# A change to a kernel

A Trainium2 kernel in raw Bass. Each change is traced through the code before it is run; then its result is given, and at the end why.

## The inputs

From the reference program:

~~~python
D_MODEL = 1024
BATCH = 1
SEQ = 1024
DEPTH = 2
CHUNK = 64
HEAD_DIM = 64
A_Q_HEADS = 8
A_KV_HEADS = 2
A_WINDOW = 128
A_WINDOW_CHUNKS = A_WINDOW // CHUNK
B_HEADS = 8
SB_BLOCK = 128
C_HEADS = 16
C_LEFT_CHUNKS = 8
C_REL_CLIP = 256
C_REL_SIZE = (CHUNK - 1) + C_REL_CLIP + 1
T5_BUCKETS = 32
T5_MAX_DIST = 128
N_GROUPS = 4
EXPERTS_PER_GROUP = 8
N_EXPERTS = N_GROUPS * EXPERTS_PER_GROUP
D_EXPERT = 512
MOE_TOP_K = 2
MOE_BLOCK = 128
DEEPNORM_ALPHA = (2 * DEPTH) ** 0.25
DEEPNORM_BETA = (8 * DEPTH) ** -0.25
LN_EPS = 1e-5
NEG_INF = -1e30
N_EVEN = (DEPTH + 1) // 2
N_ODD = DEPTH // 2
A_Q_W = A_Q_HEADS * HEAD_DIM
A_KV_W = A_KV_HEADS * HEAD_DIM
B_W = B_HEADS * HEAD_DIM
AB_SPLIT_SIZES = (A_Q_W, A_KV_W, A_KV_W, B_W, B_W, B_W)
AB_IN = sum(AB_SPLIT_SIZES)
AB_OUT = A_Q_W + B_W
C_W = C_HEADS * HEAD_DIM
kernel_name = "hybrid_swa_stickbreak_chunkattn_hmoe"
_drawn_inputs = setup_inputs
def setup_inputs(seed: int = 0) -> dict:
    key = jax.random.key(seed)
    ks = jax.random.split(key, 18)
    f32 = jnp.float32
    nrm = lambda k, shape, sc: jax.random.normal(k, shape, f32) * sc
    return {
        "x": nrm(ks[0], (BATCH, SEQ, D_MODEL), 1.0),
        "ab_w_in": nrm(ks[1], (N_EVEN, D_MODEL, AB_IN), D_MODEL ** -0.5),
        "ab_w_out": nrm(ks[2], (N_EVEN, AB_OUT, D_MODEL), AB_OUT ** -0.5 * DEEPNORM_BETA),
        "ab_sinks": nrm(ks[3], (N_EVEN, A_Q_HEADS), 0.5),
        "t5_bias": nrm(ks[4], (T5_BUCKETS, A_Q_HEADS), 0.5),
        "c_w_in": nrm(ks[5], (N_ODD, D_MODEL, 3 * C_W), D_MODEL ** -0.5),
        "c_w_out": nrm(ks[6], (N_ODD, C_W, D_MODEL), C_W ** -0.5 * DEEPNORM_BETA),
        "c_rel_bias": nrm(ks[7], (N_ODD, C_HEADS, C_REL_SIZE), 0.5),
        "ln_gain": 1.0 + nrm(ks[8], (DEPTH, 2, D_MODEL), 0.02),
        "ln_bias": nrm(ks[9], (DEPTH, 2, D_MODEL), 0.02),
        "moe_w_group": nrm(ks[10], (DEPTH, D_MODEL, N_GROUPS), D_MODEL ** -0.5),
        "moe_b_group": nrm(ks[11], (DEPTH, N_GROUPS), 0.01),
        "moe_w_router": nrm(ks[12], (DEPTH, N_GROUPS, D_MODEL, EXPERTS_PER_GROUP), D_MODEL ** -0.5),
        "moe_b_router": nrm(ks[13], (DEPTH, N_GROUPS, EXPERTS_PER_GROUP), 0.01),
        "moe_w_gate": nrm(ks[14], (DEPTH, N_EXPERTS, D_MODEL, D_EXPERT), D_MODEL ** -0.5),
        "moe_w_up": nrm(ks[15], (DEPTH, N_EXPERTS, D_MODEL, D_EXPERT), D_MODEL ** -0.5),
        "moe_w_down": nrm(ks[16], (DEPTH, N_EXPERTS, D_EXPERT, D_MODEL), D_EXPERT ** -0.5 * DEEPNORM_BETA),
    }
def setup_inputs(seed=0):
    import zlib
    import numpy as np
    out = dict(_drawn_inputs(seed))
    spreads = {}
    factors = {'ab_sinks': 25.416,
     'c_rel_bias': 2.957,
     'moe_b_group': 17.033,
     'moe_b_router': 7.258,
     't5_bias': 2.956}
    for name, (base, spread) in spreads.items():
        noise = np.random.default_rng([zlib.crc32(name.encode()), seed]).standard_normal(out[name].shape)
        drawn = base * np.exp(spread * noise) if base else spread * noise
        out[name] = jnp.asarray(drawn.astype(out[name].dtype))
    for name, factor in factors.items():
        out[name] = (out[name] * factor).astype(out[name].dtype)
    return out
~~~

## The kernel

This version passes the check below. Parts that the changes do not touch are left out, as marked.

~~~python
import math
from contextlib import ExitStack
import numpy as np
import concourse.bass as bass
import concourse.mybir as mybir
F32 = mybir.dt.float32
F32R = mybir.dt.float32r
BF16 = mybir.dt.bfloat16
I32 = mybir.dt.int32
ALU = mybir.AluOpType
ACT = mybir.ActivationFunctionType
AX = mybir.AxisListType
P = 128
SEQ = 1024
D = 1024
TILES = SEQ // P
CH = D // P
# ... lines 18 to 34 left out
AT_X_HI, AT_X_LO, AT_ROWS, AT_WORK = 0, 32, 64, 96
# ... lines 36 to 66 left out
class Layer:
    def __init__(self, pairs, first, fills):
        self.pairs = pairs
        self.steps = TILES * len(pairs)
        self.jobs = [Job(m, pairs[n]) for m, n in first]
        self.first = len(first)
        self.fills = []
        for f in fills:
            self.fills.append(list(range(len(self.jobs), len(self.jobs) + len(f))))
            self.jobs += [Job(m, pairs[n]) for m, n in f]
        self.index = {(j.m, j.pair.n): i for i, j in enumerate(self.jobs)}
        self.slot = [i if i < 3 else 0 for i in range(len(self.jobs))]
        first = range(self.first)
        halves = [(i, g) for g in range(2) for i in first]
        halves += [(i, g) for i in range(self.first, len(self.jobs)) for g in range(2)]
        self.nth = {half: n for n, half in enumerate(halves)}
        self.nth_split = {}
        for i, g in halves:
            if self.jobs[i].m != V:
# ... lines 86 to 88 left out
        for i, j in enumerate(self.jobs):
# ... lines 90 to 92 left out
        for pair, jobs in zip(pairs, self.fills):
            todo = [(i, g, part) for i in jobs for g in range(2) for part in range(2)]
# ... lines 95 to 100 left out
        for s in range(self.steps):
# ... lines 102 to 145 left out
def build(nc, x, ab_w_in, ab_w_out, ab_sinks, t5_bias, c_w_in, c_w_out, c_rel_bias, ln_gain, ln_bias,
          moe_w_group, moe_b_group, moe_w_router, moe_b_router, moe_w_gate, moe_w_up, moe_w_down, out):
    ctx = ExitStack()
    with ctx:
        def sb(name, shape, dt=F32):
            return ctx.enter_context(nc.sbuf_tensor(name, shape, dt))
        x1_dram = nc.dram_tensor("x1_rows", [SEQ, D], F32).ap()
        x2_dram = nc.dram_tensor("x2_rows", [SEQ, D], F32).ap()
        o_dram = nc.dram_tensor("expert_rows", [PAIRS, D], F32).ap()
# ... lines 155 to 169 left out
        plan = sb("plan", [P, EXTRA + 2], I32)
# ... lines 171 to 181 left out
        def place(kb, elements, dt=F32):
            names[0] += 1
            assert kb * 1024 + elements * (2 if dt == BF16 else 4) <= ARENA_KB * 1024
            return nc.alloc_sbuf_tensor_at(f"arena_{names[0]}", [P, elements], dt, offset=arena0 + int(kb * 1024))[:]
        class Pen:
            def __init__(self, kb):
                self.kb = kb
            def __call__(self, elements, dt=F32):
                a = place(self.kb, elements, dt)
                self.kb += (elements + 7) // 8 * 8 / KB
                return a
        x_hi = place(AT_X_HI, CH * SEQ, F32R).rearrange("p (c t) -> p c t", c=CH)
        x_lo = place(AT_X_LO, CH * SEQ, F32R).rearrange("p (c t) -> p c t", c=CH)
        rows_all = place(AT_ROWS, TILES * D).rearrange("p (t d) -> p t d", t=TILES)
        line_c = place(AT_WORK + 52, LINE_C)
        line_a = place(AT_WORK + 56, LINE_A)
        phase_sems = []
        def sems(*names):
            made = [nc.alloc_semaphore(n) for n in names]
            phase_sems.extend(made)
            return made
# ... lines 203 to 216 left out
        w_raw = [place(AT_WORK + 4 * m, CH * P) for m in range(3)]
# ... lines 218 to 222 left out
        def fetch_job(eng, layer, i):
            slot = LAYERS[layer].slot[i]
            for c0, w, at in LAYERS[layer].jobs[i].cols:
# ... lines 226 to 228 left out
        first_w_hi = [place(AT_WORK + 89 + 8 * i, CH * P, F32R) for i in range(2)]
        first_w_lo = [place(AT_WORK + 93 + 8 * i, CH * P, F32R) for i in range(2)]
        first_raw = [place(kb, CH * P) for kb in (AT_WORK + 93, AT_WORK + 101, 8)]
        def raw_of(layer, i):
            return first_raw[i] if layer == 1 and i < 3 else w_raw[LAYERS[layer].slot[i]]
        y_chunks = [place(AT_ROWS + 4 * n, SEQ) for n in range(CH)]
        def y_of(layer, n):
            return w_raw[0] if layer == 0 and n == CH - 1 else y_chunks[n]
        out_slots = [place(AT_WORK + 89 + 4 * i, D) for i in range(4)] + w_raw[1:3]
        out_slots += out_slots[0:2]
        out_in = lasting_sems(*[f"out_in{c}" for c in range(CH)])
        out_landed = [[(32 if c < 4 else 16) + 16 * layer for c in range(CH)] for layer in range(2)]
        def fetch_out(sp, layer, c):
            if layer == 0 and c < 4:
                for h in range(2):
                    r0 = c * DH + 256 * h
                    sp.dma_start(out_slots[c][DH * h:DH * (h + 1), :], w_out_of[0][r0:r0 + DH, :]
                                 ).then_inc(out_in[c], 16)
            else:
                sp.dma_start(out_slots[c], w_out_of[layer][c * P:(c + 1) * P, :]).then_inc(out_in[c], 16)
# ... lines 249 to 252 left out
        def split_hi(act, tile, src):
            return act.copy(tile, src)
        def split_lo(eng, tile, src, high):
            return eng.tensor_tensor(tile, src, high.bitcast(F32), ALU.subtract)
# ... lines 257 to 263 left out
        class Load:
            def __init__(self):
                pen = Pen(AT_WORK + 44)
# ... lines 267 to 269 left out
                consts_made, = sems("consts_made")
                tab_in, line_ready, ident_ready, turned, hi_kept, lo_kept, sink_in = sems(
# ... lines 272 to 307 left out
                def scalar(act, split_w, keep_half, first_split):
                    def keep_tile(t):
                        for g in (2 * t, 2 * t + 1):
                            act.wait_ge(turned, g + 1)
                            split_hi(act, cols_of(x_hi, g % 2, g // 2), by_chunk(g % 4)).then_inc(hi_kept, 1)
# ... lines 313 to 331 left out
                def vector(dve, split_w, keep_half):
                    def keep_tile(t):
                        for g in (2 * t, 2 * t + 1):
                            dve.wait_ge(hi_kept, g + 1)
                            split_lo(dve, cols_of(x_lo, g % 2, g // 2), by_chunk(g % 4),
                                     cols_of(x_hi, g % 2, g // 2)).then_inc(lo_kept, 1)
# ... lines 338 to 359 left out
                def tensor(pe, project):
                    def turn_tile(t):
                        pe.wait_ge(x_in[t], 16)
                        for g in (2 * t, 2 * t + 1):
                            if g >= 4:
                                pe.wait_ge(lo_kept, g - 3)
                            transpose_group(pe, bank(g % 4), rows_all[:, g // 2, :], 4 * (g % 2), 4, CH
                                            ).then_inc(turned, 1)
                    def first_halves(i):
                        for part in range(2):
                            project(i, 0, part)
                    pe.wait_ge(ident_ready, 2)
                    for t in range(5):
                        turn_tile(t)
                    first_halves(0)
                    turn_tile(5)
                    first_halves(1)
                    turn_tile(6)
                    first_halves(2)
                    turn_tile(7)
# ... lines 380 to 385 stand in the diff
            n_soft = sum(pair.soft for pair in plan.pairs)
            has_b = n_soft < len(plan.pairs)
            soft_steps = n_soft * TILES
            width, ahead = (256, 1) if n_a else (640, 0)
            WK = AT_WORK
            w_hi = first_w_hi + [place(WK + 32, CH * P, F32R)]
            w_lo = first_w_lo + [place(WK + 40, CH * P, F32R)]
            def w_slot(i):
                return i if i < plan.first else i % 2
            pen = Pen(WK + 12)
            q_hi, q_lo = [pen(SEQ, F32R) for _ in range(2)], [pen(SEQ, F32R) for _ in range(2)]
            k_hi, k_lo = [pen(SEQ, F32R) for _ in range(2)], [pen(SEQ, F32R) for _ in range(2)]
            v_r = [pen(SEQ) for _ in range(2)]
            assert pen.kb == WK + 52
            small = place(WK + 105, 64)
            v_t = place(WK + 4, SEQ)
            if has_b:
                keep = [pen(SEQ) for _ in range(2)]
                left = [[pen(SEQ) for _ in range(2)]]
                probs_t = [[pen(SEQ) for _ in range(2)] for _ in range(2)]
                left.append([pen(SEQ), place(AT_ROWS + 28, SEQ)])
                floor = place(WK + 8, SEQ)
                assert pen.kb <= WK + 89
                pen = Pen(WK + 60)
                biased = [pen(width + 8) for _ in range(2)]
                probs_a = [[pen(width + 8) for _ in range(2)] for _ in range(2)]
                assert pen.kb <= WK + 68
                pen = Pen(WK + 84.25)
                bias = [[pen(width) for _ in range(2)] for _ in range(2)]
                assert pen.kb <= WK + 89
            else:
                bias = [[pen(width) for _ in range(2)] for _ in range(2)]
                biased = [pen(width) for _ in range(2)]
                probs_a = [[pen(width) for _ in range(2)] for _ in range(2)]
                probs_t = [[pen(width) for _ in range(2)] for _ in range(2)]
                assert pen.kb <= WK + 89
            low = [[small[:, 2 * par + h:2 * par + h + 1] for h in range(2)] for par in range(2)]
            rowsum = [[small[:, 4 + 2 * par + h:5 + 2 * par + h] for h in range(2)] for par in range(2)]
            recip = [[small[:, 8 + 2 * par + h:9 + 2 * par + h] for h in range(2)] for par in range(2)]
            less_sinks = small[:, 16:24]
            last_values = [small[:, 24 + TILES * b:24 + TILES * (b + 1)] for b in range(2)]
# ... lines 427 to 437 stand in the diff
            t_ready, t_copied = (t_ready0, t_ready1), (t_copied0, t_copied1)
            bias_in = (bias_in0, bias_in1)
            B_TURN, B_PROJ, B_OUT = 4, 6, 7
            def need(eng, sem, n):
                if n > 0:
                    eng.wait_ge(sem, n)
            def probs_of(s, h):
                pair, t = plan.at(s)
                if pair.soft:
                    return probs_a[s % 2][h][:, ahead:]
                return left[s % 2][h][:, SEQ - pair.blocks[t] * P:]
            def b_of(pair):
                return pair.n % 2
            def score_pieces(pair, t, h):
                nk = pair.blocks[t] * P
                first = nk if nk <= BANK else nk // 2
                start = 2 * h * BANK + (0 if nk <= BANK else BANK - first)
                return start, [(a, first) for a in range(0, nk, first)]
            def score_cols(pair, t, h):
# ... lines 457 to 466 left out
            def _(sp):
# ... lines 468 to 486 left out
                sp.wait_ge(proj_done, 2 * len(plan.jobs))
# ... lines 488 to 490 left out
            def _(pe):
                def project(i, g, part):
                    steps = ((w_hi[w_slot(i)], x_hi), (w_hi[w_slot(i)], x_lo), (w_lo[w_slot(i)], x_hi))
                    for a in range(12 * part, 12 * part + 12):
# ... lines 495 to 503 left out
                        w, xs = steps[k]
                        mm = pe.matmul(job_bank(i, g), w[:, c * P:(c + 1) * P], xs[:, c, half_cols(g)],
                                       start=(a == 0), stop=(a == 23))
                    if part == 1:
                        mm.then_inc(proj_done, 1)
                def scores(s):
# ... lines 510 to 524 left out
                    for h in range(2):
                        done[h].then_inc(s_ready[h], 1)
# ... lines 527 to 544 left out
                def apply(s):
                    pair, t = plan.at(s)
                    if t % 4 == 0:
                        need(pe, y_kept, s // 4)
# ... lines 549 to 563 left out
                for s in range(plan.steps):
# ... lines 565 to 568 left out
                    if s + 1 < plan.steps:
# ... lines 570 to 580 left out
                    ahead_of_high = high(pair, t) and s + 1 < plan.steps and not plan.pieces[s][1]
# ... lines 582 to 588 left out
                apply(plan.steps - 1)
# ... lines 590 to 595 left out
            def free_for(eng, i):
                job = plan.jobs[i]
                n = job.pair.n
                if job.m == Q:
                    for h in range(2):
                        need(eng, s_ready[h], TILES * (n - 1))
                elif job.m == K and plan.before(n) is not None:
                    for h in range(2):
                        eng.wait_ge(s_ready[h], TILES * (plan.before(n) + 1))
            @block.scalar
            def _(act):
                def split_w(i):
                    act.wait_ge(raw_in[plan.slot[i]], raw_before[layer][plan.slot[i]] + plan.landed[i])
                    if i >= plan.first:
                        act.wait_ge(proj_done, plan.nth[i - 2, 1] + 1)
                    act.copy(w_hi[w_slot(i)], raw_of(layer, i)).then_inc(hi_ready, 1)
                def keep_half(i, g):
                    job = plan.jobs[i]
                    b, kv = job.pair.n % 2, job.pair.kv
                    cols = half_cols(g)
                    if job.m != V:
                        act.wait_ge(proj_done, plan.nth[i, g] + 1)
# ... lines 618 to 622 left out
                    if g == 1 and i != plan.first - 1 and plan.first <= i + 2 < len(plan.jobs):
# ... lines 624 to 639 left out
                def sigmoid(s, h):
                    pair, t = plan.at(s)
                    act.wait_ge(s_ready[h], s + 1)
# ... lines 643 to 654 left out
                lead.scalar(act, split_w, keep_half, lambda: act.wait_ge(lo_ready, 3 - lead.early))
                act.activation(small[:, 12:13], ident[:, 0:1], ACT.Exp)
                for i in range(plan.first):
                    keep_half(i, 1)
                begin(0)
                split_w(plan.first + 1)
                for s in range(plan.steps):
                    pair, t = plan.at(s)
                    if s + 1 < plan.steps:
                        begin(s + 1)
                    for i, g in plan.halves_ended(s, 0):
                        keep_half(i, g)
                    for h in range(2):
                        keep_turned(act, act.copy, s, h, "low")
                    if "values" in plan.group[s]:
                        for h in range(2):
                            keep_values(s, h)
                    if high(pair, t) and not pair.soft:
                        for h in range(2):
# ... lines 674 to 679 stand in the diff
                def split_w(i):
                    dve.wait_ge(hi_ready, i + 1 - lead.early)
                    split_lo(dve, w_lo[w_slot(i)], raw_of(layer, i), w_hi[w_slot(i)]).then_inc(lo_ready, 1)
                def keep_half(i, g):
                    job = plan.jobs[i]
                    b, kv = job.pair.n % 2, job.pair.kv
                    cols = half_cols(g)
                    if job.m == V:
                        dve.wait_ge(proj_done, plan.nth[i, g] + 1)
                    else:
                        dve.wait_ge(hi_kept, plan.nth_split[i, g] + 1)
                    if job.m == Q:
                        dve.scalar_tensor_tensor(out=q_lo[b][:, cols], in0=job_bank(i, g), scalar=DH ** -0.5,
                                                 in1=q_hi[b][:, cols].bitcast(F32), op0=ALU.mult, op1=ALU.subtract
                                                 ).then_inc(proj_kept, 1)
                    elif job.m == K:
                        split_lo(dve, k_lo[kv][:, cols], job_bank(i, g), k_hi[kv][:, cols]).then_inc(proj_kept, 1)
                    else:
                        old = [n for m, n in plan.index if m == V and n < job.pair.n]
# ... lines 699 to 705 left out
                    if g == 1 and i != plan.first - 1 and plan.first <= i + 2 < len(plan.jobs):
# ... lines 707 to 715 left out
                def lower(s, h):
                    pair, t = plan.at(s)
                    nk = pair.blocks[t] * P
                    dve.wait_ge(s_ready[h], s + 1)
# ... lines 720 to 755 left out
                def keep_y(s):
                    pair, t = plan.at(s)
                    dve.wait_ge(o_ready, s + 1)
                    y = y_of(layer, pair.n)
                    if pair.soft:
                        dve.tensor_copy(y[:, half_cols(t // 4)], bank(B_OUT)).then_inc(y_kept, 1)
                    else:
# ... lines 763 to 766 left out
                        ins.then_inc(y_kept, 1)
# ... lines 768 to 775 left out
                    dve.wait_ge(lead.sink_in, 16)
                    chain.link(dve.tensor_scalar(less_sinks, sinks[:], -1.0, None, ALU.mult))
                for i in range(plan.first):
                    keep_half(i, 1)
                begin(0)
                if plan.at(0)[0].soft:
                    scale(0)
                split_w(plan.first + 1)
                for s in range(plan.steps):
                    pair, t = plan.at(s)
                    if s + 1 < plan.steps:
                        begin(s + 1)
                    for i, g in plan.halves_ended(s, 0):
                        keep_half(i, g)
                    if s + 1 < plan.steps and plan.at(s + 1)[0].soft:
                        scale(s + 1)
                    if high(pair, t) and pair.soft:
                        for h in range(2):
                            keep_turned(dve, dve.tensor_copy, s, h, "high")
                    for i, g in plan.halves_ended(s, 1):
# ... lines 796 to 801 stand in the diff
                lead.gpsimd(pool)
                chain = Chain(pool, pool_seq)
                for n in range(n_soft):
                    pool.wait_ge(bias_in[n % 2], 32 * (n // 2 + 1))
                    first = CHUNK if n_a else 0
                    for h in range(2):
                        if first:
                            pool.memset(bias[n % 2][h][0:CHUNK, width - first:width], NEG)
                        pool.memset(bias[n % 2][h][0:CHUNK, 0:CHUNK], NEG)
                        ins = pool.memset(bias[n % 2][h][CHUNK:P, width - first - CHUNK:width], NEG)
                    ins.then_inc(bias_ready, 1)
                if has_b:
                    pool.wait_ge(lo_ready, 3)
                    pool.wait_ge(bias_ready, n_soft)
                    chain.link(pool.memset(floor, 0.0))
                    pool.affine_select(out=floor[:, SEQ - P:SEQ], in_=floor[:, SEQ - P:SEQ],
                                       compare_op=ALU.is_gt, fill=1.0, base=0,
                                       pattern=[[-1, P]], channel_multiplier=1).then_inc(consts_ready, 1)
        def norm_begin(dve, rows, t, chain, var_ready):
            st = stats[:, t % 4, :]
            dve.bn_stats(st[:, 0:6], rows[:, 0:BANK])
            chain.link(dve.bn_stats(st[:, 6:12], rows[:, BANK:D]))
            chain.link(dve.bn_aggr(st[:, 12:14], st[:, 0:12]))
            dve.tensor_scalar(st[:, 14:15], st[:, 13:14], LN_EPS, None, ALU.add).then_inc(var_ready, 1)
        def norm_root(act, t, var_ready, root_ready):
            st = stats[:, t % 4, :]
            act.wait_ge(var_ready, t + 1)
            act.activation(st[:, 15:16], st[:, 14:15], ACT.Sqrt).then_inc(root_ready, 1)
        def norm_scale(dve, t, chain, root_ready, scale_ready):
            st = stats[:, t % 4, :]
            dve.wait_ge(root_ready, t + 1)
            chain.link(dve.reciprocal(st[:, 16:17], st[:, 15:16]))
            dve.tensor_scalar(st[:, 17:18], st[:, 12:13], st[:, 16:17], -1.0, ALU.mult, ALU.mult
                              ).then_inc(scale_ready, 1)
        def norm_apply(act, rows, t, nth, scale_ready, normed):
            st = stats[:, t % 4, :]
            act.wait_ge(scale_ready, nth + 1)
            act.activation(rows, rows, ACT.Identity, bias=st[:, 17:18], scale=st[:, 16:17]).then_inc(normed, 1)
        def norm_gain(eng, rows, gain, t, normed, gained):
            eng.wait_ge(normed, t + 1)
            eng.tensor_tensor(rows, rows, gain, ALU.mult).then_inc(gained, 1)
# ... lines 843 to 849 stand in the diff
                n = f"_m{layer}"
                w_hi = place(AT_W_HI, CH * D, F32R).rearrange("p (c n) -> p c n", c=CH)
                w_lo = place(AT_W_LO, CH * D, F32R).rearrange("p (c n) -> p c n", c=CH)
                x_t = place(AT_WORK, D)
                gain_bias = place(AT_WORK + 4, 2 * D).rearrange("p (k n) -> p k n", k=2)
                (x_in, par_in, gain_in, yh_kept, yl_kept, wh_ready, wl_ready, mix_ready, added, var_ready, root_ready,
                 normed, x_turned, x_kept, x1_first, x1_out, log_ready, log_kept, chain_sem, chosen_sent, rank_ready, ones_sent,
                 list_done, lists_ready, sent, exp_done, counted, weighed,
                 route_scaled) = sems(
                     *[s + n for s in (
                         "x_in", "par_in", "gain_in", "yh_kept", "yl_kept", "wh_ready", "wl_ready", "mix_ready", "added",
                         "var_ready", "root_ready", "normed", "x_turned", "x_kept", "x1_first", "x1_out", "log_ready",
                         "log_kept", "chain", "chosen_sent", "rank_ready", "ones_sent", "list_done", "lists_ready",
                         "sent", "exp_done", "counted", "weighed", "route_scaled")])
                self.x1_first, self.x1_out = x1_first, x1_out
                self.lists_ready, self.weighed = lists_ready, weighed
                x_src = x[0] if layer == 0 else x2_dram
                N_PAR = 9
                T, G, E = TILES, GROUPS, EXPERTS
                most = 2 * max(len(group) for group in ROUTE_GROUPS)
                pen = Pen(AT_ROUTE)
                gmax, gkey, m1, m2, gap, gate, near = [pen(T) for _ in range(7)]
                gexp = pen(T * G).rearrange("p (t g) -> p t g", t=T)
                gcand, gneg = [pen(most // 2 * G).rearrange("p (t g) -> p t g", g=G) for _ in range(2)]
                sel, cand = [pen(most // 2 * E).rearrange("p (t e) -> p t e", e=E) for _ in range(2)]
# ... lines 875 to 887 left out
                one = place(AT_CHOICE, ENTRIES * E, BF16).rearrange("p (f e) -> p f e", f=ENTRIES)
                rank = place(AT_CHOICE + 1, ENTRIES)
                count_row = place(AT_CHOICE + 1.25, E)
# ... lines 891 to 894 left out
                ended = place(44, EXTRA * E).rearrange("p (j e) -> p j e", j=EXTRA)
# ... lines 896 to 902 left out
                    return bank(B_LIST if g == 0 else g - 1)
                def sync(sp):
                    for c in (4, 5):
                        fetch_out(sp, layer, c)
                    sp.dma_start(w_route[:, :, 0:G],
                                 moe_w_group[layer].rearrange("(p c) g -> p c g", c=CH)).then_inc(par_in, 16)
                    for g in range(G):
                        a = G + g * PER_GROUP
                        sp.dma_start(w_route[:, :, a:a + PER_GROUP],
                                     moe_w_router[layer, g].rearrange("(p c) e -> p c e", c=CH)).then_inc(par_in, 16)
                    sp.dma_start(b_route[:, 0:G],
                                 moe_b_group[layer:layer + 1, :].to_broadcast([P, G])).then_inc(par_in, 16)
                    sp.dma_start(b_route[:, G:],
                                 moe_b_router[layer:layer + 1].rearrange("o g e -> o (g e)").to_broadcast([P, E])
                                 ).then_inc(par_in, 16)
                    for cols, src in ((gain_cols, ln_gain), (bias_cols, ln_bias)):
                        sp.dma_start(cols, src[layer, 0:1, :].rearrange("o (p c) -> (o p) c", c=CH)
                                     ).then_inc(par_in, 16)
                    for c in (6, 7):
# ... lines 922 to 928 stand in the diff
                        sp.dma_start(gain_bias[:, k, :], src[layer, 0:1, :].to_broadcast([P, D])
                                     ).then_inc(gain_in, 16)
                    sp.wait_ge(wl_ready, CH)
                    moe.fetch(sp, 0, 0)
                    for t in range(T):
                        if t == T - 1:
                            sp.wait_ge(mix_ready, T)
                            moe.fetch(sp, 0, 1)
                        sp.wait_ge(normed, t + 1)
                        sp.dma_start(x1_dram[t * P:(t + 1) * P, :], rows_all[:, t, :]
                                     ).then_inc(x1_first if t < T // 2 else x1_out, 16)
                    moe.fetch(sp, 0, 2)
                def keep_at_work(pe, b, n):
                    for _ in range(n):
                        pe.matmul(bank(b)[:, 0:P], ident[:], ident[:], start=True, stop=True)
                def tensor(pe):
                    def sum_route():
                        pe.wait_ge(route_scaled, 1)
                        pe.matmul(bank(B_LOG)[:, 0:2 * (G + E)], ones, route_sums, start=True, stop=True
# ... lines 948 to 975 left out
                            f = ENTRY[g] + i
                            pe.wait_ge(ones_sent, f + 1)
                            mm = pe.matmul(bank(B_LIST)[:, 0:E], at_slot[:, i, :], at_block[:, i, :],
                                           start=(f == 0), stop=(f == ENTRIES - 1), skip_group_check=True)
                        mm.then_inc(list_done, 1)
                    def product(t, half, c, k, **more):
                        ys, w = ((x_hi, w_hi), (x_lo, w_hi), (x_hi, w_lo))[k]
                        return pe.matmul(bank(2 * (t % 2) + half), ys[:, c, t * P:(t + 1) * P],
                                         w[:, c, half * BANK:(half + 1) * BANK],
                                         start=(k == 0 and c == 0), stop=(k == 2 and c == CH - 1), **more)
                    def quarter(t, q):
                        half = q // 2
                        for a in range(12 * (q % 2), 12 * (q % 2) + 12):
                            mm = product(t, half, a % CH, a // CH)
                        return mm
                    def first_products(c, k, t):
                        for half in range(2):
                            mm = product(t, half, c, k, skip_group_check=True)
                        if k == 2 and c == CH - 1:
# ... lines 995 to 1010 stand in the diff
                            first_products(CH - 1, k, t)
                    for t in range(2, T):
                        pe.wait_ge(added, t - 1)
                        quarter(t, 0)
                        if t == 2:
                            sum_route()
                        router(0 if t == 2 else t - 1)
                        if t == T - 1:
                            ranks(1)
                        quarter(t, 1)
                        if t == 5:
                            ranks(0)
                        route_logits(0 if t == 2 else t - 1)
                        if t == 2:
                            router(1)
                        quarter(t, 2)
                        if t == 2:
                            route_logits(1)
                        if t == 6:
# ... lines 1030 to 1033 left out
                    ranks(2)
                    keep_at_work(pe, 0, 5)
                    router(T - 1)
                    keep_at_work(pe, 0, 3)
                    route_logits(T - 1)
                    lists(2)
                    keep_at_work(pe, 0, 11)
                    ranks(3)
                    pe.wait_ge(chosen_sent, len(ROUTE_GROUPS) + 1)
                    pe.matmul(bank(B_COUNT)[:, 0:E], ones_bf[:], so_far[:, T, :], start=True, stop=True
                              ).then_inc(counted, 1)
                    keep_at_work(pe, 0, 3)
                    lists(3)
                    keep_at_work(pe, 0, 10)
                    pe.wait_ge(lists_ready, FIRST)
                def list_extras(pe):
                    for f in range(ENTRIES):
                        pe.wait_ge(sent, MARKS)
                        mm = pe.matmul(bank(B_EXTRA)[:, 0:EXTRA], at_slot_x[:, f, :], at_block_x[:, f, :],
                                       start=(f == 0), stop=(f == ENTRIES - 1))
# ... lines 1054 to 1062 stand in the diff
                        for half in range(2):
                            act.wait_ge(x_turned, 2 * t + half + 1)
                            act.copy(x_t[:, half * BANK:(half + 1) * BANK], bank(B_TURN + half)).then_inc(x_kept, 1)
                    for t in range(T - 1):
                        norm_root(act, t, var_ready, root_ready)
                        keep_turned(t)
                    act.wait_ge(mix_ready, T)
                    split_gate(0)
                    keep_turned(T - 1)
                    norm_root(act, T - 1, var_ready, root_ready)
                    split_gate(1)
                def exponentials(act):
                    act.wait_ge(sent, EXPS)
                    act.activation(gexp, gexp, ACT.Exp)
                    act.activation(gap, gap, ACT.Exp).then_inc(exp_done, 1)
                dve_links = [0]
                def vector(dve):
# ... lines 1080 to 1088 stand in the diff
                        dve.wait_ge(mix_ready, t + 1)
                        if t == 0:
                            dve.wait_ge(x_in, 16 * T)
                        dve.scalar_tensor_tensor(out=rows, in0=rows, scalar=ALPHA, in1=bank(2 * (t % 2), 2),
                                                 op0=ALU.mult, op1=ALU.add).then_inc(added, 1)
                    def begin_norm(t):
                        dve.wait_ge(added, t + 1)
                        norm_begin(dve, rows_all[:, t, :], t, chain, var_ready)
                        if t == 0:
                            dve.wait_ge(gain_in, 32)
                    def norm_gained(t):
                        rows, st = rows_all[:, t, :], stats[:, t % 4, :]
                        dve.wait_ge(x_turned, 2 * (t + 1))
                        return dve.scalar_tensor_tensor(out=rows, in0=rows, scalar=st[:, 12:13],
                                                        in1=gain_bias[:, 0, :], op0=ALU.subtract, op1=ALU.mult)
                    def norm_factor(t):
                        st = stats[:, t % 4, :]
                        dve.wait_ge(root_ready, t + 1)
                        L(dve.reciprocal(st[:, 16:17], st[:, 15:16]))
                    def norm_ended(t):
# ... lines 1109 to 1331 left out
        ln_pars = place(176, 2 * D).rearrange("p (k n) -> p k n", k=2)
        ln_in = lasting_sems("ln_in")[0]
        class Moe:
            def __init__(self, layer):
# ... lines 1336 to 1343 left out
                self.sems = [nc.alloc_semaphore(s + self.n) for s in names]
                self.extra_sems = [nc.alloc_semaphore(s + self.n) for s in extra_names]
                self.raw = [place(AT_GATE, SLOT_W), place(0, SLOT_W), place(16, SLOT_W)]
                self.w_hi = [place(32 + 16 * w, SLOT_W, F32R) for w in range(3)]
                self.w_lo = [place(112 - 16 * w, SLOT_W, F32R) for w in range(3)]
                self.x_raw = [place(112 - 16 * w, SLOT_W) for w in range(3)]
# ... lines 1350 to 1352 left out
            def prime(self, pool):
                prime(pool, self.sems + self.extra_sems + [m for halves in self.raw_in for m in halves])
# ... lines 1355 to 1363 left out
            def run(self, before, combine):
                n = self.n
                (hi0, hi1, hi2, lo0, lo1, lo2, gate_done, up_done, down_done, xt_ready,
                 xh_kept, xl_kept, act_ready, h_ready, ht_ready, hh_kept, hl_kept, y_act, y_dve, rows_ready,
                 res_free) = self.sems
                (x_raw, x_hi_w, x_w, x_idx, x_row, x_turn, x_colh, x_cols, x_up, x_act, x_h, x_ht, x_hth, x_htl,
                 x_down, x_y) = self.extra_sems
                phase_sems.extend(self.sems + self.extra_sems + [m for halves in self.raw_in for m in halves])
                (rows_in0, rows_in1, y_out0, y_out1, x_rows_in, x_out, cleared, asked, w_sent, picked, tail_hi,
                 tail_lo) = sems(
# ... lines 1374 to 1381 left out
                w_hi, w_lo = self.w_hi, self.w_lo
                rows = [pen(D) for _ in range(2)]
                c_hi = [pen(D, F32R) for _ in range(2)]
                c_lo = [pen(D, F32R) for _ in range(2)]
                res = [pen(D) for _ in range(2)]
# ... lines 1387 to 1416 left out
                def mm_in(pe, w, b, o, wait_hi, wait_lo, wait_cols=None):
                    wait_hi()
                    parts = [(c_hi[b], w_hi[w]), (c_lo[b], w_hi[w]), (c_hi[b], w_lo[w])]
# ... lines 1420 to 1430 left out
                def mm_down(pe, wait_hi, wait_lo, half_done=None):
                    wait_hi()
                    for k, (hs, ws) in enumerate(((h_hi, w_hi[DOWN]), (h_lo, w_hi[DOWN]), (h_hi, w_lo[DOWN]))):
                        if k == 2:
                            wait_lo()
                        for s in range(2):
                            for c in range(FCH):
                                mm = pe.matmul(bank(B_Y + s), hs[:, c * P:(c + 1) * P],
                                               ws[:, c * D + s * BANK:c * D + (s + 1) * BANK],
# ... lines 1440 to 1450 left out
                def _(sp):
# ... lines 1452 to 1465 left out
                    for k, src in enumerate((ln_gain, ln_bias)):
                        sp.dma_start(ln_pars[:, k, :], src[self.layer, 1:2, :].to_broadcast([P, D])
# ... lines 1468 to 1668 left out
                def _(act):
                    def split_half(w, e, s):
                        act.wait_ge(self.raw_in[w][s], 1 + 16 * (e + 1))
                        cols = slice(s * HALF, (s + 1) * HALF)
                        act.copy(w_hi[w][:, cols], self.raw[w][:, cols]).then_inc(hi_ready[w], 1)
# ... lines 1674 to 1727 left out
                    def more(j):
                        for w in range(3):
# ... lines 1730 to 1732 left out
                            act.copy(w_hi[w], self.x_raw[w]).then_inc(x_hi_w, 1)
# ... lines 1734 to 1751 left out
                def _(dve):
                    def split_half(w, e, s):
                        cols = slice(s * HALF, (s + 1) * HALF)
                        dve.wait_ge(hi_ready[w], 1 + 2 * e + s + 1)
                        split_lo(dve, w_lo[w][:, cols], self.raw[w][:, cols], w_hi[w][:, cols]
# ... lines 1757 to 1760 left out
                    def keep_cols(e, b):
                        dve.wait_ge(xh_kept, 1 + e + 1)
                        split_lo(dve, c_lo[b], bank(B_XT, 2), c_hi[b]).then_inc(xl_kept, 1)
# ... lines 1764 to 1773 left out
                    def step(e, i, b, last):
# ... lines 1775 to 1786 left out
                        split_lo(dve, h_lo, bank(B_HT), h_hi).then_inc(hl_kept, 1)
# ... lines 1788 to 1840 left out
                    def more(j):
                        for w in range(3):
                            dve.wait_ge(x_hi_w, 1 + 3 * j + w + 1)
                            ins = split_lo(dve, w_lo[w], self.x_raw[w], w_hi[w])
                        ins.then_inc(x_w, 1)
                        dve.wait_ge(x_colh, 1 + j + 1)
                        split_lo(dve, c_lo[0], bank(B_XT, 2), c_hi[0]).then_inc(x_cols, 1)
# ... lines 1848 to 1850 left out
                        split_lo(dve, h_lo, bank(B_HT), h_hi).then_inc(x_htl, 1)
# ... lines 1852 to 1862 left out
        class Combine:
            def __init__(self, layer):
                self.layer, self.last = layer, layer == 1
                self.firsts = [place(kb, D) for kb in (128, 136, 140, 112, 120, 96, 104, 160)]
                self.seconds = [place(kb, D) for kb in (132, 144, 148, 116, 124, 100, 108, 164)]
                self.rows = [place(AT_ROWS + 4 * t, D) for t in range(TILES)]
# ... lines 1869 to 1872 left out
                self.diags = [[place(AT_GATE + t + k / 2, P) for t in range(TILES)] for k in range(2)]
                homes = (32, 36, 40, 12) + ((16, 20, 24, 28) if self.last else ())
                self.x1 = [place(kb, D) for kb in homes] + self.rows[self.ahead:]
                self.tail_hi, self.tail_lo = place(156, D, F32R), place(152, D, F32R)
                self.picks = place(AT_PICKS, SEQ, F32R)
# ... lines 1878 to 1904 left out
            def split_early_hi(self, act, i):
                if not self.last:
                    act.wait_ge(raw_in[i], raw_before[1][i] + LAYERS[1].landed[i])
                    split_hi(act, first_w_hi[i], first_raw[i]).then_inc(early_hi, 1)
            def split_early(self, dve, i):
                if not self.last:
                    dve.wait_ge(early_hi, i + 1)
                    split_lo(dve, first_w_lo[i], first_raw[i], first_w_hi[i])
# ... lines 1913 to 1975 left out
            def begin(self):
# ... lines 1977 to 1979 left out
                (summed, added, var_ready, root_ready, scale_ready, normed, gained, shifted, ended, turned,
                 hi_kept, lo_kept, out_done, chain_sem) = sems(*[s + n for s in (
# ... lines 1982 to 2050 left out
                def scalar(act, split_w=None, keep_half=None, first_split=None):
                    def keep_tile(t):
# ... lines 2053 to 2055 left out
                        for g in (2 * t, 2 * t + 1):
                            act.wait_ge(turned, g + 1)
                            split_hi(act, cols_of(x_hi, g % 2, g // 2), by_chunk(g % 2)).then_inc(hi_kept, 1)
# ... lines 2059 to 2077 left out
                def vector(dve, split_w=None, keep_half=None):
                    chain = Chain(dve, chain_sem)
                    def keep_tile(t):
                        for g in (2 * t, 2 * t + 1):
                            dve.wait_ge(hi_kept, g + 1)
                            split_lo(dve, cols_of(x_lo, g % 2, g // 2), by_chunk(g % 2),
                                     cols_of(x_hi, g % 2, g // 2)).then_inc(lo_kept, 1)
# ... lines 2085 to 2160 left out
        for layer in range(2):
# ... lines 2162 to 2168 left out
def kernel(**inputs):
# ... lines 2170 to 2177 left out
    out = nc.dram_tensor("out_rows", (1, SEQ, D), F32, kind="ExternalOutput").ap()
# ... lines 2179 to 2181 left out
~~~

## The check

Each version is built for the chip and then run in the instruction-level simulator with its race detector on. The run must end, and the outputs must be finite and agree with the reference within bounds. A version can fail by a data race, a semaphore race, a deadlock, NaN or inf, wrong values, a read of memory that it has not written, or a refusal by the build. The simulator fills memory that was never written with NaN and refuses most reads of bytes that still belong to an earlier tile.

## Change 1, to the kernel above

~~~diff
--- before.py
+++ after.py
@@ -380,6 +380,9 @@
                     pe.wait_ge(lo_kept, 2 * TILES)
                 self.half_ready = lambda pe: pe.wait_ge(lo_kept, TILES)
                 self.sync, self.gpsimd, self.scalar, self.vector, self.tensor = sync, gpsimd, scalar, vector, tensor
+        AT_W_HI, AT_W_LO = AT_WORK + 12, AT_WORK + 44
+        Y_EARLY = 2
+        out_hi = place(AT_W_HI, CH * D, F32R).rearrange("p (c n) -> p c n", c=CH)
         def attention(layer, lead):
             plan = LAYERS[layer]
             n_a = sum(pair.kind == "a" for pair in plan.pairs)
@@ -427,11 +430,11 @@
             (hi_ready, lo_ready, proj_done, hi_kept, proj_kept, o_ready, y_kept, bias_ready, dve_seq, pool_seq,
              consts_ready, s_ready0, s_ready1, s_read0, s_read1, low_ready0, low_ready1, e_ready0, e_ready1,
              p_ready0, p_ready1, t_ready0, t_ready1, t_copied0, t_copied1, bias_in0,
-             bias_in1) = sems(*[f"{s}_{layer}" for s in (
+             bias_in1, y_hi) = sems(*[f"{s}_{layer}" for s in (
                  "hi_ready", "lo_ready", "proj_done", "hi_kept", "proj_kept", "o_ready", "y_kept", "bias_ready",
                  "dve_seq", "pool_seq", "consts_ready", "s_ready0", "s_ready1", "s_read0", "s_read1", "low_ready0",
                  "low_ready1", "e_ready0", "e_ready1", "p_ready0", "p_ready1",
-                 "t_ready0", "t_ready1", "t_copied0", "t_copied1", "bias_in0", "bias_in1")])
+                 "t_ready0", "t_ready1", "t_copied0", "t_copied1", "bias_in0", "bias_in1", "y_hi")])
             s_ready, s_read = (s_ready0, s_ready1), (s_read0, s_read1)
             low_ready, e_ready = (low_ready0, low_ready1), (e_ready0, e_ready1)
             p_ready = (p_ready0, p_ready1)
@@ -674,6 +677,15 @@
                             keep_turned(act, act.copy, s, h, "high")
                     for i, g in plan.halves_ended(s, 1):
                         keep_half(i, g)
+                act.wait_ge(proj_done, 2 * len(plan.jobs))
+                for c in range(Y_EARLY):
+                    act.wait_ge(y_kept, 2 * (c + 1))
+                    split_hi(act, x_hi[:, c, :], y_of(layer, c)).then_inc(y_hi, 1)
+                    if c == 0:
+                        for h in range(2):
+                            act.wait_ge(s_ready[h], plan.steps - TILES)
+                        act.wait_ge(out_in[0], out_landed[layer][0])
+                        split_hi(act, out_hi[:, 0, :], out_slots[0])
             @block.vector
             def _(dve):
                 chain = Chain(dve, dve_seq)
@@ -796,6 +808,8 @@
                         keep_half(i, g)
                     if s > 0 and s % 4 == 0:
                         keep_y(s - 1)
+                dve.wait_ge(y_hi, 1)
+                split_lo(dve, x_lo[:, 0, :], y_of(layer, 0), x_hi[:, 0, :])
                 keep_y(plan.steps - 1)
             @block.gpsimd
             def _(pool):
@@ -843,7 +857,6 @@
         def norm_shift(pool, rows, shift, t, gained, shifted):
             pool.wait_ge(gained, t + 1)
             pool.tensor_tensor(rows, rows, shift, ALU.add).then_inc(shifted, 1)
-        AT_W_HI, AT_W_LO = AT_WORK + 12, AT_WORK + 44
         class MixerOut:
             def __init__(self, layer, moe):
                 self.layer, self.moe = layer, moe
@@ -922,7 +935,8 @@
                         sp.wait_ge(wl_ready, c - 5)
                         fetch_out(sp, layer, c)
                     for t in range(T):
-                        sp.wait_ge(yl_kept, t + 1)
+                        if t > 0:
+                            sp.wait_ge(yl_kept, t)
                         sp.dma_start(rows_all[:, t, :], x_src[t * P:(t + 1) * P, :]).then_inc(x_in, 16)
                     sp.wait_ge(wl_ready, 6)
                     for k, src in enumerate((ln_gain, ln_bias)):
@@ -995,16 +1009,17 @@
                             mm.then_inc(mix_ready, 1)
                     for c in range(CH - 1):
                         for k in range(3):
-                            if k == 0:
-                                pe.wait_ge(yh_kept, c + 1)
-                                pe.wait_ge(wh_ready, c + 1)
-                            if k == 1:
-                                pe.wait_ge(yl_kept, c + 1)
+                            if k == 0 and c >= Y_EARLY:
+                                pe.wait_ge(yh_kept, c + 1 - Y_EARLY)
+                            if k == 0 and c > 0:
+                                pe.wait_ge(wh_ready, c)
+                            if k == 1 and c > 0:
+                                pe.wait_ge(yl_kept, c)
                             if k == 2:
                                 pe.wait_ge(wl_ready, c + 1)
                             for t in range(2):
                                 first_products(c, k, t)
-                    pe.wait_ge(yl_kept, CH)
+                    pe.wait_ge(yl_kept, CH - 1)
                     pe.wait_ge(wl_ready, CH)
                     for t in range(2):
                         for k in range(3):
@@ -1054,9 +1069,11 @@
                     mm.then_inc(counted, 1)
                 def scalar(act, split_gate):
                     for c in range(CH):
-                        split_hi(act, x_hi[:, c, :], y_of(layer, c)).then_inc(yh_kept, 1)
-                        act.wait_ge(out_in[c], out_landed[layer][c])
-                        split_hi(act, w_hi[:, c, :], out_slots[c]).then_inc(wh_ready, 1)
+                        if c >= Y_EARLY:
+                            split_hi(act, x_hi[:, c, :], y_of(layer, c)).then_inc(yh_kept, 1)
+                        if c > 0:
+                            act.wait_ge(out_in[c], out_landed[layer][c])
+                            split_hi(act, w_hi[:, c, :], out_slots[c]).then_inc(wh_ready, 1)
                     def keep_turned(t):
                         if t >= 1:
                             act.wait_ge(log_ready, t + 1)
@@ -1080,9 +1097,11 @@
                     chain = Chain(dve, chain_sem)
                     L = chain.link
                     for c in range(CH):
-                        dve.wait_ge(yh_kept, c + 1)
-                        split_lo(dve, x_lo[:, c, :], y_of(layer, c), x_hi[:, c, :]).then_inc(yl_kept, 1)
-                        dve.wait_ge(wh_ready, c + 1)
+                        if c >= Y_EARLY:
+                            dve.wait_ge(yh_kept, c + 1 - Y_EARLY)
+                        if c > 0:
+                            split_lo(dve, x_lo[:, c, :], y_of(layer, c), x_hi[:, c, :]).then_inc(yl_kept, 1)
+                            dve.wait_ge(wh_ready, c)
                         split_lo(dve, w_lo[:, c, :], out_slots[c], w_hi[:, c, :]).then_inc(wl_ready, 1)
                     def add(t):
                         rows = rows_all[:, t, :]
~~~

### Trace

1. The diff, hunk by hunk.
 - `AT_W_HI, AT_W_LO` move above `attention`. `Y_EARLY = 2` and `out_hi = place(AT_W_HI, ...)` are new.
 - `attention` gains one semaphore, `y_hi`.
 - The ACT tail in attention writes `x_hi` chunks 0 and 1, and `out_hi[:, 0, :]`.
 - The DVE tail writes `x_lo[:, 0, :]` before the last `keep_y`.
 - In `MixerOut`, the sync loads of `rows_all`, the PE waits, and the ACT and DVE chunk loops are renumbered.

2. Addresses. `AT_WORK` is 96, so `out_hi` starts at 108 KiB and chunk 0 covers 108..112, because D fp32 values are 4 KiB. `MixerOut` places its own `w_hi` at the same `AT_W_HI`, with the same dtype and rearrangement. Chunk 0 is therefore written under `out_hi` and read under `w_hi`, at the same bytes. Are those bytes written before the first read? Yes, by the ACT copy, if attention ends before the mixer starts; step 8 tests that. Nothing printed ties a read to the name that wrote it, because these are fixed-offset allocations.

3. What lives at 108..112 during attention? `pen = Pen(WK + 12)` begins there, and its first 4 KiB tensor is `q_hi[0]`. The assert `pen.kb == WK + 52` agrees with ten 4 KiB tensors. Does the new copy destroy a live `q_hi[0]`?
 - `b = job.pair.n % 2`, and there are eight pairs: `CH` is 8, layer 0 has 4 + 4 head pairs, layer 1 has 16 heads.
 - `free_for` waits on `TILES * (n - 1)`, so `n` is the order in steps. The last pair is n = 7 and uses `q_hi[1]`.
 - Pair 6 is the last reader of `q_hi[0]`, in steps 48..55.
 - The copy follows `act.wait_ge(s_ready[h], plan.steps - TILES)`, which is 56 for both h. `s_ready` counts one per step and head, as `act.wait_ge(s_ready[h], s + 1)` shows. All pair 6 scores are complete by then.
 - The DVE also reads `q_hi[b]` as `in1` when it makes `q_lo`. The scores use that product, and the DVE signals it by `proj_kept`. The PE wait itself is in left-out lines, but the kernel needs it for `q_lo` anyway.
 The overlap is deliberate and held apart.

4. The source, `out_slots[0]`, is at 185..189, which is also `first_w_hi[0]`. The fetch of chunks 0..3 must be in left-out lines 488 to 490, after `sp.wait_ge(proj_done, 2 * len(plan.jobs))`, because the mixer's sync starts at chunk 4. The ACT waits for `out_landed[layer][0]`: 32 in layer 0 (two DMAs of 16) and 48 in layer 1 (16 more). These are the full totals for that dedicated semaphore. The Trainium skill's DMA page says that only the full count means that all the data landed, and this wait asks for it.

5. `x_hi` chunks 0 and 1 (0..8 KiB) and `x_lo` chunk 0 (32..36 KiB) are the projection inputs. The ACT waits for `proj_done` at `2 * len(plan.jobs)`. Each job gives two increments, at `part == 1`, so no projection still reads. The DVE passes `y_hi >= 1`, which the ACT signals after that wait, so the order carries over to `x_lo`. The other attention tensors printed are at 64 KiB or above, apart from `first_raw[2]` at 8 KiB, which the two chunks stop short of.

6. Is the attention output there? `keep_y` adds one `y_kept` per four steps; the PE's `need(pe, y_kept, s // 4)` agrees. Pair 0 is complete at 2 and pair 1 at 4, and the ACT waits for exactly `2 * (c + 1)`. `y_of` gives `y_chunks[0]` and `[1]`, at 64..72; `left[1][1]` is at 92..96, elsewhere.
 Could the tail deadlock? The DVE waits for `y_hi` before its last `keep_y`. Besides the `proj_done` wait of step 5, the ACT's first split needs only `y_kept >= 2`, which the `keep_y` calls at s = 4 and s = 8 supply. By s = 60 there are 15. The last `keep_y` is not needed by any new ACT wait. No cycle.
 The DVE's `x_lo` split reads `x_hi` after `y_hi`, and its own earlier `y` through `y_kept` → ACT → `y_hi`. This matters, since the Trainium skill's VectorE page says that the DRAIN after every DVE op does not make a same-engine read after write safe. Here a semaphore chain does.

7. Operand legality. The new ops are SBUF-to-SBUF ACT copies into F32R and a DVE subtract with all operands at partition 0. The shapes match: `x_hi[:, c, :]` and `y` are [128, 1024], and `out_hi[:, 0, :]` and `out_slots[0]` are [128, 1024].

8. The ACT copy into `out_hi` has no increment, and `MixerOut` reads chunk 0 with no wait. Is there a boundary? The removed code gives evidence. The old `split_hi(act, x_hi[:, c, :], y_of(layer, c))` read `y` written by the DVE without any `y_kept` wait, up to chunk 7, which the last `keep_y` wrote. It also overwrote `x_hi` with no `proj_done` wait. The old mixer thus already relied on an ordered phase boundary covering engine completion. Attention has its own `block` functions and the mixer is written as separate methods. The joining lines 2162 to 2168 are left out, so this rests on that evidence.

9. Recount the mixer.
 - `yh_kept`: c = 2..7, six increments. The PE and DVE wait `c + 1 - Y_EARLY`: c = 2 → 1, c = 6 → 5, and on the DVE also c = 7 → 6. Matches.
 - `wh_ready`: c = 1..7, value c at chunk c. Both consumers wait for c, the PE up to c = 6. Matches.
 - `yl_kept`: c = 1..7. The PE at k = 1 waits for c, and at the end for `CH - 1` = 7. Matches.
 - `wl_ready`: still eight increments; the PE's `c + 1`, `CH` and sync's `c - 5` are unchanged.
 PE trips: c = 0 waits only for `wl_ready` 1 at k = 2; c = 1 waits for `wh_ready` 1 and `yl_kept` 1, with `x_hi` chunk 1 from attention; c = 6 waits for `yh_kept` 5, `wh_ready` 6, `yl_kept` 6. Chunk 7 is covered by the final two waits, because the DVE waited on `yh_kept` 6 and `wh_ready` 7 first.

10. Is `x_in` overwriting rows too soon? `rows_all[:, t, :]` shares bytes with `y_chunks[t]`. For t = 0 both readers are in attention, so no wait is needed. For t = 1, `yl_kept` 1 follows the DVE read of chunk 1, whose ACT read was in attention. For t = 7 the wait is 7. Correct. `out_slots[6]` is `out_slots[0]`; its refill waits for `wl_ready` 1, after the DVE's read of chunk 0, while the ACT read of it was in attention. Correct.

11. Earlier PE start: banks 0..3 are written at c = 0 without waits, but attention's ACT and DVE bank reads are before the boundary of step 8. One more semaphore is taken through `sems`, into `phase_sems`; the total cannot be formed.

12. Weighing. No count disagrees and no overwritten buffer is live. The riskiest new access is the copy into `out_hi[:, 0, :]` over `q_hi[0]`, closed by `act.wait_ge(s_ready[h], plan.steps - TILES)`. Residual doubt lies in the left-out boundary and in any left-out wait on a renumbered semaphore. The forecast is a pass.

Verdict before the run: it passes the check (chance of passing: 81 in 100).

### Result

The version read memory that it had not written, or went out of bounds.

~~~text
RuntimeError: Attempt to read data for sbuf tensor arena_126_5425 (id: 146) accessed memory that's potentially conflicting with
  - arena_28_76 (line 185, 
~~~

## Trying a fix

The message refuses a read through arena_126_5425, because its bytes conflict with arena_28_76; the text after "line 185," is cut off. Counting the printed `place` calls in order gives 27 up to the four new tensors of `out_slots`, so `out_hi` is likely number 28. Number 126 is then likely `w_hi` of `MixerOut`, a second allocation at the same 108 KiB. The ACT tail of attention writes chunk 0 under `out_hi`; the mixer no longer writes it and reads it under `w_hi`. Step 2 called equal addresses enough, but the bytes still belong to the tensor that wrote them. The repair must give writer and reader one handle. Aliasing `w_hi` to `out_hi` does this for every reader and keeps the early copy. `x_hi`, `x_lo` and `y_of` already use shared handles.

~~~diff
--- before.py
+++ after.py
@@ -862,5 +862,5 @@
                 self.layer, self.moe = layer, moe
                 n = f"_m{layer}"
-                w_hi = place(AT_W_HI, CH * D, F32R).rearrange("p (c n) -> p c n", c=CH)
+                w_hi = out_hi
                 w_lo = place(AT_W_LO, CH * D, F32R).rearrange("p (c n) -> p c n", c=CH)
                 x_t = place(AT_WORK, D)
~~~

Chunk 0 is now written and read under one tensor, and chunks 1 to 7 keep their writer in the mixer, so the refused read disappears in both layers. Addresses, shapes and semaphore counts stay as they were, and one fixed allocation fewer is made per layer. The remaining risk is a race or a second ownership conflict in left-out lines that the first stop hid; the recounted waits make that unlikely. Chance of passing: 86 in 100.

The patched version passed the check.

The run confirms that one handle for writer and reader removes the refusal, and that no second fault stood behind it; the patched version was not run on a chip. The number 28 for `out_hi` counts on no `place` call in the left-out lines, as "likely" says. The patch touches only the handle `w_hi`, so the pass bears out that the refused read went through it. The patch only quiets the check: the addresses, instructions and waits stay the same, so the program does the same work, and the early copy is kept whole.

## Why change 1 failed

The deciding rule is one of ownership: bytes belong to the tensor through which they were last written, and most reads through another tensor are refused, whatever the addresses. It comes from the check's text, which "refuses most reads of bytes that still belong to an earlier tile".

Before the change, the mixer wrote every chunk through its own `w_hi`, which protected its reads. The Trainium skill's SBUF page describes an operand as a start address with steps and counts, with no owner, so this fault alone would not harm a chip (not run).

On a chip. Only the checker objects to this; by the code and the pages no harm to the result on a chip follows (not run).

The trace in hindsight. Step 2 went wrong. It found the double placement and then closed the matter with "Nothing printed ties a read to the name that wrote it". That was assumed against the check's text, and the passing run of the patched version bears the text out.

The code showed the rest. `place` calls `nc.alloc_sbuf_tensor_at(f"arena_{names[0]}", ...)`, with a fresh name per call, and `if c > 0:` removed the only chunk 0 write through the mixer's `w_hi`. By contrast `x_hi` and `x_lo` are single objects shared by both phases.

Step 12 ranked the copy over `q_hi[0]` as the riskiest access. The order there does hold, but the riskier access was the mixer's read of that copy. Step 4 placed the fetch of chunks 0 to 3 in lines it could not see. The semaphore recounts in step 9 hold.

To carry over. When a write is moved to an earlier phase of an arena kernel, check that the later reader uses the same tensor object as the writer: in this simulator equal offsets under two allocated names do not count as written.
